# A change to a kernel

A Trainium2 kernel in raw Bass. Each change is traced through the code before it is run; then its result is given, and at the end why.

## The inputs

From the reference program:

~~~python
D_MODEL = 1024
BATCH = 1
SEQ = 256
DEPTH = 1
CHUNK = 64
D_RNN = 1280
H_RNN = 16
RNN_BLOCK = D_RNN // H_RNN
CONV_A = 4
LRU_C = 8.0
H_ATT = 16
HEAD_DIM = 64
D_ATT = H_ATT * HEAD_DIM
Q_BLOCK = 128
D_FF = 3 * D_MODEL
CONV_F = 3
N_BRANCH = 2
D_IN = 2 * D_RNN + 3 * D_ATT + H_ATT + N_BRANCH * D_MODEL
RMS_EPS = 1e-6
DEPTH_2 = 2
N_MIXERS = 2
N_A_LAYERS = (DEPTH_2 + 1) // 2
N_B_LAYERS = DEPTH_2 // 2
HGRN_EXPAND = 128
HGRN_HEADS = D_MODEL // HGRN_EXPAND
HGRN_FDIM = HGRN_HEADS * HGRN_EXPAND
HGRN_IDIM = D_MODEL // HGRN_HEADS
HGRN_CHUNK = 64
ATTN_HEADS = 8
ATTN_HEAD_DIM = D_MODEL // ATTN_HEADS
MOBA_BLOCK = 256
MOBA_TOPK = 3
MOBA_QCHUNK = 32
REL_BUCKETS = 32
REL_MAX_DISTANCE = 1024
D_FF_2 = -(-(8 * D_MODEL) // (3 * 256)) * 256
_drawn_inputs = setup_inputs
def setup_inputs(seed=0):
    out = dict(first_inputs(seed))
    for name, value in second_inputs(seed + 1).items():
        if name != "x":
            out[name + "_2"] = value
    return out
def setup_inputs(seed=0):
    import zlib
    import numpy as np
    out = dict(_drawn_inputs(seed))
    spreads = {}
    factors = {'b_rg_a': 8.0,
     'b_rg_x': 8.0,
     'b_merge': 8.0,
     'conv_f_b': 5.976,
     'norm_mix_2': 6.742,
     'norm_ffn_2': 4.567,
     'hgrn_lb_logits_2': 8.0,
     'hgrn_out_norm_2': 8.0,
     'final_norm_2': 2.832}
    for name, (base, spread) in spreads.items():
        noise = np.random.default_rng([zlib.crc32(name.encode()), seed]).standard_normal(out[name].shape)
        drawn = base * np.exp(spread * noise) if base else spread * noise
        out[name] = __import__('jax').numpy.asarray(drawn.astype(out[name].dtype))
    for name, factor in factors.items():
        out[name] = (out[name] * factor).astype(out[name].dtype)
    return out
~~~

## The kernel

This version passes the check below. Parts that the changes do not touch are left out, as marked.

~~~python
from contextlib import ExitStack
import concourse.bass as bass
from concourse import mybir
F32 = mybir.dt.float32
F32R = mybir.dt.float32r
I32 = mybir.dt.int32
ACT = mybir.ActivationFunctionType
ALU = mybir.AluOpType
AX = mybir.AxisListType
P = 128
S = 256
D = 1024
C = D // P
# ... lines 14 to 28 left out
APART = 5
GT = 5
GATE_ENDS = [7, 15, 21, 29, 35, 4 * 2 * GT]
PHASES = [("xa", R, R), ("v", C, C), ("gates", len(GATE_ENDS), 0), ("ga", R, R), ("qk", 2 * C, 2 * C), ("sa", C, C), ("sb", C, C),
          ("pb", C, C), ("pa", R, C), ("wo", C, C), ("up", 2 * F1, 2 * F1), ("down", F1, C),
# ... lines 34 to 36 left out
PART, TILE = {}, {}
# ... lines 38 to 55 left out
def build(nc, stream, par_d, x_d, wf_d, table_d, onehot_d, ident_d, mask_d, lmask_d, out_d):
    scr = nc.dram_tensor("bias_rows", [H_MOBA, P, EXT], F32, kind="Internal")
    row = nc.dram_tensor("bias_row", [H_MOBA, EXT], F32, kind="Internal")
    with ExitStack() as ctx:
        def sb(name, shape, dt=F32):
            return ctx.enter_context(nc.sbuf_tensor(name, shape, dt))
        def sem(name):
            return ctx.enter_context(nc.semaphore(name))
# ... lines 64 to 68 left out
        F = sb("work", [P, UNITS, S])
# ... lines 70 to 86 left out
        RSTD = F[:, 81, :]
        SQT, ACC, SQL = F[:, 24, :], F[:, 25, :], F[:, 26, :]
        M = F[:, 12:20, :]
        SQ, HT = F[:, 60:68, :], F[:, 32:40, :]
        RES = {"ffn": u_two[:, 0:APART, :, :], "n0": h_two[:, 0:APART, :, :]}
        BRANCH = {"ffn": u_two[:, APART:2 * APART, :, :], "n0": u_two[:, 0:APART, :, :]}
        BRANCH_SUM = F[:, 26, :]
        SQ_NEXT = F[:, 27, :]
        BY_ACT = {"post": 2, "post2": 1, "final": 1}
        APART_BEFORE = {"ffn": 0, "n0": APART}
# ... lines 97 to 132 left out
            h = 2 ** (l - 1)
            return units(u, 0, [[h, 2], [2 * h, C * P // (2 * h)], [1, h]])
        def block_decay(l, start, dims):
            u, o = BLOCK_DECAY[l]
            return units(u, o + start, dims)
        def decay_later(l):
            n = C * P >> l
            return block_decay(l, 1, [[n - 1, 2], [2, n // 2], [0, 2 ** l]])
        def decay_early(l):
            n = C * P >> l
            return block_decay(l, 0, [[n + 1, 2], [2, n // 2], [0, 2 ** l]])
        def compact(l):
            if l == 0:
                return units(U_PDC, 0, [[C * GRP + 1, 2], [2, C * GRP // 2], [1, 1]])
            h = 2 ** (l - 1)
            return units(U_PDC, h, [[C * GRP - h, 2], [2 * h, C * GRP // (2 * h)], [1, h]])
        def lev_before(l):
            return l if l <= TAKEN else TAKEN + 2 * (l - TAKEN)
        pd_spread = sem("pd_spread")
        H_REV, RSTD_REV = u_two[:, 2 * C:3 * C, :, 0:P], F[:, 51, 0:P]
        h_turned, rstd_turned = sem("h_turned"), sem("rstd_turned")
        FG_T, QR_T, KK_T, KR_T, QS_T, PD_T = (toks(x) for x in (FG, QR, KK, KR, QS, PD))
        MQ, MK, MV = F[:, 0:8, :], F[:, 8:16, :], F[:, 32:40, :]
        BIAS = flat(F[:, 68:80, :]).rearrange("p (h e) -> p h e", h=H_MOBA)
        def col(name, c=0):
            return par[:, COLS[name] + c:COLS[name] + c + 1]
        def both_gains(norm, c):
            e = 67 + C * list(APART_BEFORE).index(norm) + c
            return der[:, e:e + 1]
        def dcol(name, e):
            return par[:, bass.ds(e + COLS[name], 1)]
        D_SP, D_NSP, D_LB, D_1LB, D_T, D_E, D_EPS = 0, 10, 20, 28, 36, 46, 63
        touch = der[:, 62:63]
        RCOL = der[:, 64:66]
        landed = [sem(f"part_landed{i}") for i in range(RING)]
        hi_ready, lo_ready = sem("hi_ready"), sem("lo_ready")
        hi_half, lo_half = sem("first_half_hi"), sem("first_half_lo")
        part_done, evacuated = sem("part_done"), sem("evacuated")
        x_in = [sem(f"x_half_in{i}") for i in range(2)]
        par_in, gain_in, wf_in, tab_in, cst_in, x_back, lm_in, bias_in = (
            sem(n) for n in ("par_in", "first_gain_in", "wf_in", "table_in", "const_in", "x_back", "lmask_in", "bias_in"))
        row_out, ext_out, out_done = sem("bias_row_out"), sem("bias_rows_out"), sem("out_done")
        ones_ready = sem("ones_ready")
        sq_ready, stat_done, ms_log, rstd_ready = (
            sem(n) for n in ("square_ready", "stat_done", "mean_square_log", "rstd_ready"))
        ht_ready, hh_ready, hl_ready, x_ready = sem("h_ready"), sem("h_hi_ready"), sem("h_lo_ready"), sem("x_ready")
        post_t = sem("post_scaled")
        ext_mm, ext_ready = sem("bias_rows_made"), sem("bias_rows_ready")
        act_step, dve_step, pool_step = sem("act_step"), sem("dve_step"), sem("pool_step")
        der_ready, sp_ln, lb_exp = sem("derived_ready"), sem("softplus_ln"), sem("lb_exp")
        f_mm, f_ln, cum_ready, cumt_mm, cumt_ready, k_zero, cum_rows, qz_one = (
            sem(n) for n in ("f_mm", "f_ln", "cum_ready", "cum_t_mm", "cum_t_ready", "keys_zeroed", "cum_rows_in",
                             "queries_all_one"))
        tap_done, taps_done, xch_ready, xcl_ready = (
            sem(n) for n in ("tap_done", "taps_done", "xc_hi_ready", "xc_lo_ready"))
        gates_evac, ix_done, tanh_done, decay_done, gain_done, root_done, scan_done, ya_done, yah, yal = (
            sem(n) for n in ("gates_evac", "ix_done", "tanh_done", "decay_done", "gain_done", "root_done",
                             "scan_done", "ya_done", "ya_hi_ready", "ya_lo_ready"))
        s_mm, s_evac, mx_done, negmax, exp_done, rsum_done, p_ready, pt_mm, pt_copied, pv_mm, y_hi, y_lo = (
            sem(n) for n in ("scores_mm", "scores_evac", "max_done", "negmax_ready", "exp_done", "rsum_ready",
                             "probs_ready", "probs_t_mm", "probs_t_copied", "pv_mm", "y_hi_ready", "y_lo_ready"))
        merged, mh, ml = sem("merged"), sem("merged_hi"), sem("merged_lo")
        pair_free, gate_ready, uh_ready, ul_ready = (
            sem(n) for n in ("pair_free", "gate_ready", "u_hi_ready", "u_lo_ready"))
        f_ready, k_ready, bd_ready = sem("f_ready"), sem("k_ready"), sem("block_decay")
        pd_zero = sem("pd_zeroed")
        packed, k_up, q_up, lev_mm, lev_sel, px_copied = (
            sem(n) for n in ("keys_packed", "keys_decayed", "queries_decayed", "level_mm", "level_taken", "cross_copied"))
        pair_keys, q_early = sem("neighbour_keys"), sem("queries_early")
        o_mm, o_sq, o_sum, o_gated = sem("o_mm"), sem("o_squared"), sem("o_squares_added"), sem("o_gated")
        bias_masked = sem("bias_masked")
        acc_ready, col_log, col_ready = sem("squares_summed"), sem("column_log"), sem("column_rstd")
        u_conv, f_raw, q_ready, og_ready = sem("conv_tap_ready"), sem("forget_sigmoid"), sem("q_ready"), sem("og_ready")
        oh_hi, oh_lo = sem("o_hi_ready"), sem("o_lo_ready")
# ... lines 207 to 213 stand in the diff
            sem(n) for n in ("wf_split", "f_normed", "merge_gate_ready", "out_sent", "result_scaled"))
        low_out, half_added = sem("low_half_out"), sem("half_added")
        f_part = sem("forget_part_normed")
        square_done, b_done, gelu_done = (sem(n) for n in ("decay_squared", "b_done", "gelu_done"))
        gates_mm, cross_in = sem("gates_mm"), [sem(f"neighbours_in{g}") for g in range(2)]
        def gate_out(i):
            return bank[GATE_BANKS[i // 2]][:, i % 2 * S:i % 2 * S + S]
        block = ctx.enter_context(nc.Block())
        def token_bank(name, q, tok):
            return bank[(TILE[name] + 2 * q + tok) % BANKS]
        def lin(i, m, c):
            return c if isinstance(i, int) else i * m + c
        class Chain:
            def __init__(self, eng, s):
                self.eng, self.s, self.n = eng, s, 0
            def wait(self, ins):
                ins.then_inc(self.s, 1)
                self.n += 1
                self.eng.wait_ge(self.s, self.n)
        NORMS = {n: i for i, n in enumerate(["mix", "post", "ffn", "post2", "n0", "o", "f0", "n1", "f1", "final"])}
        X_SRC = {"ffn": (x_ready, 0), "n0": (x_ready, C), "f0": (x_ready, 2 * C), "n1": (evacuated, TILE["down1"]),
                 "f1": (evacuated, TILE["mo"]), "final": (evacuated, TILE["down2"])}
        PAIR_SUMS = ["mix", "ffn", "n0"]
        POOL_SUMS = ["post", "post2", "o", "f0", "n1", "f1", "final"]
        LAST_BY_ACT = ["post", "post2", "final"]
        NEXT = {"mix": "mix_pre", "ffn": "ffn_pre", "n0": "norm_mix", "f0": "norm_ffn", "n1": "norm_mix",
                "f1": "norm_ffn"}
        GAIN0 = {"mix": 0, "ffn": 0, "n0": 0, "f0": 0, "n1": C, "f1": C}
        PA_PARTS = [range((R * t - 1) // BLK + 1 if t else 0, (R * t + R - 1) // BLK + 1) for t in range(C)]
        SCANS = {}
        for t in range(R):
            SCANS.setdefault(H_FOX + 5 + 3 * t // 2, []).append(t)
        LOW_BEFORE, _n = {}, 0
        for name, n_tiles in (("pb", C), ("pa", C - 1), ("down", C - 1), ("up1", 2 * F2), ("down1", C - 1),
                              ("mqk", 2 * C - 2), ("up2", 2 * F2), ("down2", C - 1)):
            LOW_BEFORE[name] = _n
            _n += n_tiles
        HALVES = {"up1": 0, "up2": 2 * F2}
        RESULT = [(0, 1), (1, 2), (2, 4), (4, 6), (6, 8)]
        H_COUNT = {n: 8 * i for i, n in enumerate(["mix", "ffn", "n0", "f0", "n1", "f1"])}
        @block.sync
        def _(sp):
            sp.dma_start(par[:, 0:C], par_d[:, 0:C]).then_inc(gain_in, 16)
            for n in range(RING):
                if n < 2:
                    half = slice(n * C // 2, (n + 1) * C // 2)
                    sp.dma_start(X[:, half, :], x_d[:, half, :]).then_inc(x_in[n], 16)
                sp.dma_start(raw[:, n, :], stream[n]).then_inc(landed[n], 16)
            sp.dma_start(par[:, C:NCOL], par_d[:, C:NCOL]).then_inc(par_in, 16)
            loops = (PARTS - RING) // RING
            def load(i, c):
                sp.wait_ge(lo_ready, lin(i, RING, c) - RING + 1)
                src = (stream[bass.ds(lin(i, RING, c), 1), :, :].rearrange("o p f -> p (o f)")
                       if not isinstance(i, int) else stream[c])
                sp.dma_start(raw[:, c % RING, :], src).then_inc(landed[c % RING], 16)
            with sp.Fori(1, 1 + loops) as i:
                for c in range(RING):
                    load(i, c)
            for c in range(RING * (1 + loops), PARTS):
                load(0, c)
            for n in range(0, len(RESULT), 2):
                a, e = RESULT[n]
                sp.wait_ge(ht_ready, n + 1)
                sp.dma_start(out_d[:, a:e, :], HT[:, a:e, :]).then_inc(out_sent, 16)
            sp.wait_ge(out_sent, 16 * ((len(RESULT) + 1) // 2))
        @block.scalar
        def _(act):
            A = nc.scalar.activation
            def hi(i, m, c):
                if isinstance(i, int) and c >= PARTS:
                    return
                slot = c % RING
                act.wait_ge(landed[slot], lin(i, 16 * m // RING, 16 * (c // RING + 1)))
                A(w_hi[:, slot, :], raw[:, slot, :], ACT.Copy).then_inc(hi_ready, 1)
# ... lines 288 to 297 left out
            def rms(norm, columns=False):
                act.wait_ge(stat_done, NORMS[norm] + 1)
# ... lines 300 to 302 left out
                A(RSTD, bank[4][:, 0:S], ACT.Ln, scale=1.0 / D, bias=eps).then_inc(ms_log, 1)
                act.wait_ge(ms_log, NORMS[norm] + 1)
                A(RSTD, RSTD, ACT.Exp, scale=-0.5).then_inc(rstd_ready, 1)
# ... lines 306 to 313 left out
            def branch_high(norm, c):
                A(BRANCH[norm][:, c, 0, :], M[:, c, :], ACT.Copy, scale=both_gains(norm, c)).then_inc(branch_hi, 1)
            def split(norm, c):
# ... lines 317 to 323 left out
                if norm in ("ffn", "n0", "f0"):
# ... lines 325 to 491 left out
            for t in range(C):
                multiplied(PART["wo"] + t)
                if t == 0:
                    norm_tables()
                if t == C - 2:
                    A(SQ_NEXT, out_of(TILE["wo"] + t), ACT.Square).then_inc(next_sq, 1)
                if t == C - 1:
                    A(SQL, out_of(TILE["wo"] + t), ACT.Square).then_inc(last_sq, 1)
                A(M[:, t, :], out_of(TILE["wo"] + t), ACT.Copy).then_inc(evacuated, 1)
                if t == C - 1:
                    rms("post")
                hi(0, 0, PART["wo"] + t + HI_AHEAD)
# ... lines 504 to 506 left out
                if 1 <= t <= APART:
                    residual_high("ffn", t - 1)
                    act.wait_ge(evacuated, TILE["wo"] + t)
# ... lines 510 to 540 left out
            for j in range(F1):
                multiplied(PART["down"] + j)
                if j == F1 - 1:
                    A(SQL, out_of(TILE["down"] + j // 3), ACT.Square).then_inc(last_sq, 1)
                    act.wait_ge(evacuated, TILE["down"] + j // 3)
                    A(M[:, j // 3, :], out_of(TILE["down"] + j // 3), ACT.Copy).then_inc(evacuated, 1)
                elif j % 3 == 2:
                    low_half(TILE["down"] + j // 3)
                if j == 0:
                    norm_tables()
                if j == F1 - 1:
                    rms("post2")
                hi(0, 0, PART["down"] + j + HI_AHEAD)
# ... lines 554 to 558 left out
                if j % 3 == 1 and c < APART:
                    residual_high("n0", c)
                if j in (F1 - 3, F1 - 2):
                    act.wait_ge(evacuated, TILE["down"] + APART)
                    for c in range(3) if j == F1 - 3 else range(3, APART):
                        branch_high("n0", c)
            for c in range(C):
                split("n0", c)
            multiplied(PART["hf"])
            hi(0, 0, PART["hf"] + HI_AHEAD)
            rms("n0")
# ... lines 570 to 722 left out
                hi(0, 0, PART["down2"] + j + HI_AHEAD)
                if j == 3 * C - 4:
                    norm_tables()
                if j % 3 == 2:
                    c = j // 3
                    act.wait_ge(evacuated, TILE["down2"] + c + 1)
                    if c == C - 1:
                        A(SQL, X[:, c, :], ACT.Square).then_inc(last_sq, 1)
                    A(HT[:, c, :], X[:, c, :], ACT.Copy, scale=col("final", c)).then_inc(fin_scaled, 1)
            rms("final")
            for n in range(1, len(RESULT), 2):
                a, e = RESULT[n]
                act.wait_ge(ht_ready, n + 1)
                act.dma_start(out_d[:, a:e, :], HT[:, a:e, :]).then_inc(out_done, 16)
            act.wait_ge(out_done, 16 * (len(RESULT) // 2))
        @block.vector
        def _(dve):
            v = nc.vector
            chain = Chain(dve, dve_step)
            def lo(i, m, c):
                if isinstance(i, int) and c >= PARTS:
                    return
                slot = c % RING
                dve.wait_ge(hi_ready, lin(i, m, c + 1))
                v.tensor_tensor(w_lo[:, slot, :], raw[:, slot, :], w_hi[:, slot, :].bitcast(F32),
                                ALU.subtract).then_inc(lo_ready, 1)
            def lo_halves(c):
                for a, e, ready, s in ((0, BLK * P // 2, hi_half, lo_half), (BLK * P // 2, BLK * P, hi_ready, lo_ready)):
                    dve.wait_ge(ready, c + 1)
                    v.tensor_tensor(w_lo[:, c, a:e], raw[:, c, a:e], w_hi[:, c, a:e].bitcast(F32),
                                    ALU.subtract).then_inc(s, 1)
            def multiplied(c, i=0, m=0):
                dve.wait_ge(part_done, lin(i, m, c + 1))
            def out_of(t):
                return bank[t % BANKS][:, 0:S]
            def step(name, j):
                lo(0, 0, PART[name] + j + LO_AHEAD)
            def columns(n):
                dve.wait_ge(col_mm, n)
                v.tensor_copy(RCOL, bank[4][:, S:S + 2]).then_inc(col_ready, 1)
            def rstd(norm):
                dve.wait_ge(rstd_ready, NORMS[norm] + 1)
            def h_low(norm, c):
                dve.wait_ge(hh_ready, H_COUNT[norm] + c + 1)
                v.scalar_tensor_tensor(out=h_lo[:, c, :], in0=X[:, c, :], scalar=col(NEXT[norm], GAIN0[norm] + c),
                                       in1=h_hi[:, c, :].bitcast(F32), op0=ALU.mult,
                                       op1=ALU.subtract).then_inc(hl_ready, 1)
            def whole(dst, name, t, low=LOW):
                dve.wait_ge(low_out, LOW_BEFORE[name] + t + 1)
                return v.tensor_tensor(dst, out_of(TILE[name] + t), low[:, (TILE[name] + t) % BANKS, :], ALU.add)
            def residual_low(norm, c):
                dve.wait_ge(res_hi, APART_BEFORE[norm] + c + 1)
                v.scalar_tensor_tensor(out=RES[norm][:, c, 1, :], in0=X[:, c, :], scalar=col(NEXT[norm], GAIN0[norm] + c),
                                       in1=RES[norm][:, c, 0, :].bitcast(F32), op0=ALU.mult,
                                       op1=ALU.subtract).then_inc(res_lo, 1)
            def branch_low(norm, c):
                dve.wait_ge(branch_hi, APART_BEFORE[norm] + c + 1)
                v.scalar_tensor_tensor(out=BRANCH[norm][:, c, 1, :], in0=M[:, c, :], scalar=both_gains(norm, c),
                                       in1=BRANCH[norm][:, c, 0, :].bitcast(F32), op0=ALU.mult,
                                       op1=ALU.subtract).then_inc(branch_lo, 1)
            def rooted_branch(norm):
                dve.wait_ge(branch_mm, list(APART_BEFORE).index(norm) + 1)
                v.tensor_tensor(BRANCH_SUM, bank[6][:, 0:S], RSTD, ALU.mult).then_inc(branch_sum, 1)
            def with_branch(norm, t):
                n = list(APART_BEFORE).index(norm)
                dve.wait_ge(branch_sum, 2 * n + 1)
                v.tensor_tensor(BRANCH_SUM, out_of(t), BRANCH_SUM, ALU.add).then_inc(branch_sum, 1)
                dve.wait_ge(branch_sum, 2 * n + 2)
            def normed(dst, t):
                v.tensor_tensor(dst, out_of(t), RSTD, ALU.mult).then_inc(evacuated, 1)
            def add_normed(norm, gain, n0, after):
                rstd(norm)
                def scaled(c, n):
                    dve.wait_ge(evacuated, TILE["wo" if norm == "post" else "down"] + c + n)
# ... lines 797 to 803 stand in the diff
                added(0)
                scaled(1, 1)
# ... lines 806 to 812 stand in the diff
                    h_low(after, c)
                h_low(after, C - 1)
                rooted_branch(after)
            v.memset(der[:, D_EPS - 1:D_EPS + 1], EPS).then_inc(der_ready, 1)
            v.memset(ones[:, :], 1.0).then_inc(ones_ready, 1)
            dve.wait_ge(gain_in, 16)
            for c in range(C):
                h_low("mix", c)
                if c % 4 == 3:
                    lo_halves(c // 4)
            lo(0, 0, 2)
            step("xa", 0)
            step("xa", 1)
            step("xa", 2)
            rstd("mix")
            dve.wait_ge(par_in, 16)
            def stage_parameters():
                l0, l1 = (par[:, COLS["lb"] + C * r:COLS["lb"] + C * r + C] for r in range(2))
                chain.wait(v.tensor_tensor(der[:, D_LB:D_LB + C], l0, l1, ALU.max))
                for r, l in enumerate((l0, l1)):
                    v.tensor_tensor(der[:, D_E + C * r:D_E + C * r + C], l, der[:, D_LB:D_LB + C],
                                    ALU.subtract).then_inc(der_ready, 1)
            def forget_weights():
                dve.wait_ge(wf_in, 16)
                w = wf[:, :].rearrange("p (c o f) -> p c o f", c=C, o=1)
                v.tensor_copy(WF_TWO[:, :, 0:2, :], w.to_broadcast([P, C, 2, H_FOX])).then_inc(wf_split, 1)
                dve.wait_ge(wf_split, 1)
                v.tensor_tensor(WF_TWO[:, :, 2:3, :], w, WF_TWO[:, :, 0:1, :].bitcast(F32),
                                ALU.subtract).then_inc(wf_split, 1)
            def taps(p):
                pair = (2 * p, 2 * p + 1)
                for j in (1, 2, 3):
                    for t in pair:
                        if j == 1:
                            dve.wait_ge(xc_tap, t + 1)
                        else:
                            dve.wait_ge(tap_step, 4 * p + 2 * (j - 2) + t % 2 + 1)
                        ins = v.scalar_tensor_tensor(out=XC[:, t, j:S], in0=XA[:, t, 0:S - j],
                                                     scalar=col("conv_w", (3 - j) * R + t), in1=XC[:, t, j:S],
                                                     op0=ALU.mult, op1=ALU.add)
                        ins.then_inc(taps_done if j == 3 else tap_step, 1)
            for p in range(R // 2):
                for t in (2 * p, 2 * p + 1):
                    multiplied(PART["xa"] + t)
                    normed(XA[:, t, :], TILE["xa"] + t)
                if p >= 1:
                    lo(0, 0, 2 * p + 5)
                if p == 2:
                    forget_weights()
                if p == 3:
                    columns(1)
                if p >= 1:
                    taps(p - 1)
                if 2 * p + 2 < R:
                    lo(0, 0, 2 * p + 6)
            def parameters():
                lam = par[:, COLS["lam"]:COLS["lam"] + R]
                dve.wait_ge(sp_ln, 1)
                chain.wait(v.tensor_scalar(der[:, D_NSP:D_NSP + R], lam, -1.0, 0.0, ALU.mult, ALU.max))
                chain.wait(v.tensor_tensor(der[:, D_SP:D_SP + R], der[:, D_SP:D_SP + R], der[:, D_NSP:D_NSP + R],
                                           ALU.add))
                chain.wait(v.tensor_scalar(der[:, D_NSP:D_NSP + R], der[:, D_SP:D_SP + R], -LRU_C, None, ALU.mult))
                v.tensor_scalar(der[:, D_SP:D_SP + R], der[:, D_SP:D_SP + R], LRU_C, None,
                                ALU.mult).then_inc(der_ready, 1)
                dve.wait_ge(lb_exp, 2)
                e0, e1 = (der[:, D_E + C * r:D_E + C * r + C] for r in range(2))
                chain.wait(v.tensor_tensor(e1, e0, e1, ALU.add))
                chain.wait(v.reciprocal(e1, e1))
                chain.wait(v.tensor_tensor(der[:, D_LB:D_LB + C], e0, e1, ALU.mult))
                v.tensor_scalar(der[:, D_1LB:D_1LB + C], der[:, D_LB:D_LB + C], -1.0, 1.0, ALU.mult,
                                ALU.add).then_inc(der_ready, 1)
            def forget_sums():
                dve.wait_ge(f_ln, 1)
                z, az = att_s[0:H_FOX, 0, 0:S], att_s[0:H_FOX, 1, 0:S]
# ... lines 887 to 890 left out
            for n in range(C):
                if n >= 1:
                    step("v", n)
                if n == 0:
                    dve.wait_ge(f_mm, 1)
                    for k in range(2):
                        rows = slice(32 * k, 32 * k + H_FOX)
                        v.tensor_tensor(att_s[0:H_FOX, k, 0:S], bank[7][rows, 0:S], RSTD[rows, :],
# ... lines 899 to 906 left out
            for n in range(len(GATE_ENDS)):
# ... lines 908 to 910 left out
                if n == 1:
                    for k, (post, pre) in enumerate((("mix_post", "ffn_pre"), ("ffn_post", "norm_mix"))):
                        a, b, e = COLS[post], COLS[pre], 67 + C * k
# ... lines 914 to 968 left out
            for s in range(4 * C):
# ... lines 970 to 982 left out
                elif s % 2:
                    for o in (0, DH_FOX):
                        rows = slice(o, o + DH_FOX)
                        ins = v.tensor_tensor(KZ[o // DH_FOX][rows, t, :], out_of(TILE["qk"] + s)[rows, :], RSTD[rows, :],
                                              ALU.mult)
                    ins.then_inc(evacuated, 1)
                else:
                    for o in (0, DH_FOX):
                        rows = slice(o, o + DH_FOX)
                        ins = v.scalar_tensor_tensor(out=QZ[o // DH_FOX][rows, t, :], in0=out_of(TILE["qk"] + s)[rows, :],
                                                     scalar=DH_FOX ** -0.5, in1=RSTD[rows, :], op0=ALU.mult,
# ... lines 994 to 1027 left out
            for t in range(C):
                step("wo", t)
                if t == 1:
                    dve.wait_ge(x_back, 16)
                if 1 <= t <= APART:
                    residual_low("ffn", t - 1)
                    branch_low("ffn", t - 1)
            add_normed("post", "mix_post", 0, "ffn")
            def up_evict(i, p):
                for j in (2 * p, 2 * p + 1):
                    multiplied(PART["up"] + j, i, 4)
                    if isinstance(i, int) and j == 0:
                        with_branch("ffn", TILE["up"])
                        v.tensor_tensor(UB[:, j, :], BRANCH_SUM, RSTD, ALU.mult).then_inc(evacuated, 1)
# ... lines 1042 to 1074 left out
            for j in range(F1):
                if j >= 1:
                    step("down", j)
# ... lines 1078 to 1083 left out
                if j % 3 == 2 and t < C - 1:
                    dve.wait_ge(low_out, LOW_BEFORE["down"] + t + 1)
                    v.tensor_tensor(M[:, t, :], out_of(TILE["down"] + t), LOW[:, (TILE["down"] + t) % BANKS, :],
                                    ALU.add).then_inc(evacuated, 1)
                if j % 3 == 1 and t < APART:
                    residual_low("n0", t)
                if j in (F1 - 3, F1 - 2):
                    for c in range(3) if j == F1 - 3 else range(3, APART):
                        branch_low("n0", c)
            add_normed("post2", "ffn_post", C, "n0")
# ... lines 1094 to 1100 left out
            def normed_halves(dst, c, t):
                src = out_of(t)
                if t == TILE["hf"]:
                    with_branch("n0", t)
                    src = BRANCH_SUM
                v.tensor_tensor(dst[:, 0, c, :], src[:, 0:P], RSTD[:, 0:P], ALU.mult)
                v.tensor_tensor(dst[:, 1, c, ::-1], src[:, P:S], RSTD[:, P:S], ALU.mult).then_inc(evacuated, 1)
            step("hf", 0)
            step("hf", 1)
            rstd("n0")
# ... lines 1111 to 1218 left out
            for t in range(C):
                multiplied(PART["ho"] + t)
                normed(M[:, t, :], TILE["ho"] + t)
# ... lines 1222 to 1228 left out
                v.tensor_tensor(X[:, t, :], X[:, t, :], M[:, t, :], ALU.add).then_inc(x_ready, 1)
# ... lines 1230 to 1249 left out
            def swiglu(name, norm, pairs0):
# ... lines 1251 to 1253 left out
                def pair_tile(i, j, ahead=LO_AHEAD):
# ... lines 1255 to 1263 left out
                    v.tensor_tensor(dst, dst, RSTD, ALU.mult).then_inc(evacuated, 1)
# ... lines 1265 to 1287 left out
            for s in range(2 * C):
# ... lines 1289 to 1295 left out
                if s < 2 * C - 2:
                    chain.wait(whole(dst, "mqk", s))
                    v.tensor_tensor(dst, dst, RSTD, ALU.mult).then_inc(evacuated, 1)
# ... lines 1299 to 1314 left out
            for a, e in RESULT:
                dve.wait_ge(fin_scaled, e)
                root = RSTD.rearrange("p (o t) -> p o t", o=1).to_broadcast([P, e - a, S])
                v.tensor_tensor(HT[:, a:e, :], HT[:, a:e, :], root, ALU.mult).then_inc(ht_ready, 1)
        @block.gpsimd
        def _(pool):
# ... lines 1321 to 1326 left out
                    if c == 3:
                        pool.wait_ge(pair_sum, 5 * PAIR_SUMS.index(norm) + 2)
                        g.tensor_tensor(SQ[:, 3, :], SQ[:, 3, :], SQ[:, 1, :], ALU.add).then_inc(pair_sum, 1)
            pool.wait_ge(x_in[1], 16)
            pool.dma_start(onehot, onehot_d).then_inc(tab_in, 16)
            pool.dma_start(table, table_d).then_inc(tab_in, 16)
            pool.dma_start(wf[:, :], wf_d).then_inc(wf_in, 16)
            pool.dma_start(ident[:, :], ident_d).then_inc(cst_in, 16)
            pool.dma_start(mask[:, :], mask_d).then_inc(cst_in, 16)
            pair_sums("mix")
            for t in range(R):
                pool.wait_ge(xch_ready, t + 1)
                g.tensor_tensor(u_lo[:, t, :], XC[:, t, :], u_hi[:, t, :].bitcast(F32),
                                ALU.subtract).then_inc(xcl_ready, 1)
                if t % GT in (GT - 3, GT - 1):
                    pool.wait_ge(xcl_ready, t + 1)
                    n = R + (GT - 2) * (t // GT)
                    rows = slice(HALF, P) if t % GT == GT - 3 else slice(0, HALF)
                    pool.dma_start(u_two[rows, n:n + GT - 2, :, :],
                                   u_two[rows, t - GT + 3:t + 1, :, :]).then_inc(cross_in[t // GT], 16)
                if t == 5:
                    pool.wait_ge(ext_ready, 1)
                    pool.dma_start(bass.AP(tensor=row, offset=0, ap=[[EXT, H_MOBA], [1, EXT]]), ext).then_inc(row_out, 16)
            pool.wait_ge(hh_ready, C)
            pool.wait_ge(hl_ready, C)
            for k in KZ:
                g.memset(k, 0.0).then_inc(k_zero, 1)
            for q in QZ:
                g.memset(q, 1.0).then_inc(qz_one, 1)
            pool.wait_ge(k_zero, 2)
            pool.wait_ge(cum_ready, 1)
            for o in range(2):
                pool.dma_start(CUM_ROW[o], ncum[o:H_FOX:2, :]).then_inc(cum_rows, 16)
            for t in range(R):
                pool.wait_ge(gates_evac, t + 1 + GT * (t // GT))
                pool.wait_ge(xcl_ready, R)
                pool.wait_ge(lo_ready, PART["gates"] + LO_AHEAD + 2 + t // 2)
                g.tensor_tensor(IG[:, t, :], IG[:, t, :], XC[:, t, :], ALU.mult).then_inc(ix_done, 1)
            for t in range(R):
                pool.wait_ge(decay_done, t + 1)
                if t >= 2:
                    pool.wait_ge(gain_done, t - 1)
                g.tensor_tensor(ASQ[:, t % 2, :], RG[:, t, :], RG[:, t, :], ALU.mult).then_inc(square_done, 1)
                pool.wait_ge(evacuated, TILE["ga"] + t + 1)
                g.tensor_tensor(GA[:, t, :], GA[:, t, :], RSTD, ALU.mult).then_inc(ga_normed, 1)
            pool.wait_ge(root_done, 1)
            for t in range(R + 2):
                if t < R:
                    g.tensor_tensor(IG[:, t, :], IG[:, t, :], XC[:, t, :], ALU.mult).then_inc(b_done, 1)
                if t >= 2:
                    pool.wait_ge(scan_done, t - 1)
                    pool.wait_ge(gelu_done, 1)
                    g.tensor_tensor(GA[:, t - 2, :], GA[:, t - 2, :], XC[:, t - 2, :], ALU.mult).then_inc(ya_done, 1)
            pool.wait_ge(row_out, 16)
            pool.dma_start(bass.AP(tensor=scr, offset=0, ap=[[P * EXT, H_MOBA], [EXT, P], [1, EXT]]),
                           bass.AP(tensor=row, offset=0, ap=[[EXT, H_MOBA], [0, P], [1, EXT]])).then_inc(ext_out, 16)
            pool.wait_ge(merged, C)
            pool.dma_start(X, x_d).then_inc(x_back, 16)
            pool.dma_start(LM, lmask_d).then_inc(lm_in, 16)
            pool.wait_ge(ml, C)
            g.memset(PD, 0.0).then_inc(pd_zero, 1)
            g.memset(PDC, 0.0).then_inc(pd_zero, 1)
            for pair in range(2):
                g.memset(PB[:, pair, 0:1], 0.0).then_inc(pair_free, 1)
            def squares(norm, src, count, n0):
                N = C - BY_ACT.get(norm, 0)
                for c in range(N):
                    pool.wait_ge(count, n0 + c + 1)
                    if c == 0:
                        chain.wait(g.tensor_tensor(ACC, src[:, c, :], src[:, c, :], ALU.mult))
                    else:
                        chain.wait(g.tensor_tensor(SQT, src[:, c, :], src[:, c, :], ALU.mult))
                        ins = g.tensor_tensor(ACC, ACC, SQT, ALU.add)
                        if c < N - 1:
# ... lines 1401 to 1406 stand in the diff
                g.tensor_tensor(PB[:, pair, :], GB[:, pair, :], YB[:, 2 * pair + 1, :], ALU.mult).then_inc(pair_free, 1)
                pool.wait_ge(pair_free, lin(i, 2, 2 + pairs0 + pair + 1))
                dst_h, dst_l = u_hi[:, bass.ds(i * 2 + pair, 1), :], u_lo[:, bass.ds(i * 2 + pair, 1), :]
                g.tensor_copy(dst_h, PB[:, pair:pair + 1, :]).then_inc(uh_ready, 1)
                pool.wait_ge(uh_ready, lin(i, 2, pairs0 + pair + 1))
                g.tensor_tensor(dst_l, PB[:, pair:pair + 1, :], dst_h.bitcast(F32), ALU.subtract).then_inc(ul_ready, 1)
            def swiglu(name, pairs0):
                with pool.Fori(0, F2 // 2) as i:
# ... lines 1415 to 1420 stand in the diff
            n = F1 - 2
            pool.wait_ge(gate_ready, n + 1)
            pool.wait_ge(taps_done, R + 2 * n + 2)
            g.tensor_tensor(PB[:, 0, :], GB[:, 0, :], YB[:, 1, :], ALU.mult).then_inc(pair_free, 1)
            pool.wait_ge(pair_free, 2 + n + 1)
            g.tensor_copy(u_hi[:, n, :], PB[:, 0, :]).then_inc(uh_ready, 1)
# ... lines 1427 to 1432 stand in the diff
            pool.wait_ge(rstd_ready, NORMS["n0"] + 1)
            g.tensor_copy(RSTD_REV, RSTD[:, P:S][:, ::-1]).then_inc(rstd_turned, 1)
            pool.wait_ge(o_sq, 2)
            g.tensor_tensor(ACC, SQ[:, 0, :], SQ[:, 1, :], ALU.add).then_inc(o_sum, 1)
            for c in range(2, C):
                pool.wait_ge(o_sq, c + 1)
                pool.wait_ge(o_sum, c - 1)
                g.tensor_tensor(ACC, ACC, SQ[:, c, :], ALU.add).then_inc(acc_ready if c == C - 1 else o_sum, 1)
            pool.wait_ge(sq_ready, C * len(PAIR_SUMS) + 2)
            g.tensor_tensor(ACC, SQ[:, 0, :], SQ[:, 1, :], ALU.add).then_inc(o_sum, 1)
            for c in range(2, C):
                pool.wait_ge(sq_ready, C * len(PAIR_SUMS) + c + 1)
                pool.wait_ge(o_sum, C - 2 + c - 1)
                g.tensor_tensor(ACC, ACC, SQ[:, c, :], ALU.add).then_inc(acc_ready if c == C - 1 else o_sum, 1)
            swiglu("up1", F1)
            pool.wait_ge(ext_out, 16)
            for j, (a, e) in enumerate([(0, P), (P, EXT)]):
                pool.dma_start(BIAS[:, :, a:e], bass.AP(tensor=scr, offset=255 - P * j,
                               ap=[[EXT - 1, P], [P * EXT, H_MOBA], [1, e - a]])).then_inc(bias_in, 16)
            squares("n1", X, *X_SRC["n1"])
            squares("f1", X, *X_SRC["f1"])
            swiglu("up2", F1 + F2)
            squares("final", X, *X_SRC["final"])
        @block.tensor
        def _(pe):
            mm = nc.tensor.matmul
            def three(t, slot, b, r_two, start, stop, wide=False):
                s = slice(b * P, (b + 1) * P)
                if wide:
                    pair, own = bank[t % BANKS][:, :], bank[t % BANKS][:, 0:S]
                    both = r_two.rearrange("p z t -> p (z t)")
                    if not stop:
                        mm(pair, w_hi[:, slot, s], both, start=start, stop=False)
                    last = mm(own, w_lo[:, slot, s], r_two[:, 0, :], start=False, stop=False)
                    if stop:
                        last = mm(pair, w_hi[:, slot, s], both, start=False, stop=True)
                    return last
                out = bank[t % BANKS][:, 0:S] if isinstance(t, int) else t
                mm(out, w_hi[:, slot, s], r_two[:, 0, :], start=start, stop=False)
                mm(out, w_hi[:, slot, s], r_two[:, 1, :], start=False, stop=False)
                return mm(out, w_lo[:, slot, s], r_two[:, 0, :], start=False, stop=stop)
            def free_bank(i, m, t):
                if t >= BANKS or not isinstance(i, int):
                    pe.wait_ge(evacuated, lin(i, m, t - BANKS + 1))
            def tile(i, c, t, x_two=h_two, low=None, n0=0, blocks=range(BLK), wide=False):
                if blocks[0] == 0:
                    if isinstance(i, int) and c < 2:
                        pe.wait_ge(lo_half, c + 1)
                    else:
                        pe.wait_ge(lo_ready, lin(i, 4, c + 1))
                    free_bank(i, 4, t)
                for b in blocks:
                    if b == BLK // 2 and isinstance(i, int) and c < 2:
                        pe.wait_ge(lo_ready, c + 1)
                    if low is not None:
                        pe.wait_ge(low, n0 + b + 1)
                    last = three(t, c % RING, b, x_two[:, b, :, :], b == 0, b == BLK - 1, wide)
                if blocks[-1] == BLK - 1:
                    last.then_inc(part_done, 1)
            def tiles(c, t, n, x_two=h_two, wide=False):
                with pe.Fori(0, n // 4) as i:
                    for j in range(4):
                        tile(i, c + j, t + j, x_two, wide=wide)
            def stat(norm, columns=False):
                pe.wait_ge(acc_ready, POOL_SUMS.index(norm) + 1)
                last = mm(bank[4][:, 0:S], ones[:, :], ACC, start=True, stop=norm not in LAST_BY_ACT)
                if norm == "post":
                    pe.wait_ge(next_sq, 1)
                    mm(bank[4][:, 0:S], ones[:, :], SQ_NEXT, start=False, stop=False)
                if norm in LAST_BY_ACT:
                    pe.wait_ge(last_sq, LAST_BY_ACT.index(norm) + 1)
                    last = mm(bank[4][:, 0:S], ones[:, :], SQL, start=False, stop=True)
                if columns:
                    for tok in range(2):
                        last = mm(bank[4][:, S + tok:S + tok + 1], ACC[:, tok * P:(tok + 1) * P], ones[:, 0:1],
# ... lines 1508 to 1517 left out
            def columns(norm):
                pe.wait_ge(rstd_ready, NORMS[norm] + 1)
                if norm == "n0":
                    pe.wait_ge(rstd_turned, 1)
                for tok in range(2):
                    row = RSTD_REV[0:1, :] if tok and norm == "n0" else RSTD[0:1, tok * P:(tok + 1) * P]
                    last = mm(bank[4][:, S + tok:S + tok + 1], row, ones[0:1, 0:1], start=True, stop=True)
                last.then_inc(col_mm, 1)
            def after_norm(norm, name, n, wide=False):
# ... lines 1527 to 1546 left out
                tiles(c + 4, t + 4, n - 4, wide=wide)
            def sum_apart(norm, name, post):
                c, t, n0 = PART[name], TILE[name], APART_BEFORE[norm]
                pe.wait_ge(lo_ready, c + 1)
                free_bank(0, 0, t)
                stat(post)
                for b in range(APART):
                    pe.wait_ge(res_lo, n0 + b + 1)
                    last = three(t, c % RING, b, RES[norm][:, b, :, :], b == 0, False)
                last.then_inc(res_mm, 1)
                for b in range(APART):
                    pe.wait_ge(branch_lo, n0 + b + 1)
                    last = three(bank[6][:, 0:S], c % RING, b, BRANCH[norm][:, b, :, :], b == 0, b == APART - 1)
                last.then_inc(branch_mm, 1)
            def after_branch(norm, name, n):
# ... lines 1562 to 1567 left out
                for b in range(BLK):
                    pe.wait_ge(hl_ready, H_COUNT[norm] + b + 1)
                    for j in range(1 if b < APART else 0, 3):
# ... lines 1571 to 1577 left out
                tiles(c + 4, t + 4, n - 4)
            def token_part(name, p, low=None, n0=0, rev=False):
# ... lines 1580 to 1583 left out
                for j in range(2):
                    b = 2 * (p % 4) + j
                    f = slice(j * 4 * P, (j + 1) * 4 * P)
                    if low is not None:
                        pe.wait_ge(low, n0 + b + 1)
# ... lines 1589 to 1595 left out
            def down(name, KT, n0):
                for j in range(24):
# ... lines 1598 to 1601 left out
                    for b in range(min(BLK, KT - BLK * (j % 3))):
                        k = BLK * (j % 3) + b
                        if j < 3:
                            pe.wait_ge(ul_ready, n0 + k + 1)
# ... lines 1606 to 1663 left out
            tiles(PART["ga"], TILE["ga"], 8)
# ... lines 1665 to 1717 left out
            tiles(PART["sb"], TILE["sb"], C)
            pe.wait_ge(y_lo, C)
            tiles(PART["pb"], TILE["pb"], C, u_two, wide=True)
# ... lines 1721 to 1733 left out
            tile(0, PART["wo"], TILE["wo"], low=ml)
            for t in range(1, C):
                tile(0, PART["wo"] + t, TILE["wo"] + t)
            sum_apart("ffn", "up", "post")
            after_branch("ffn", "up", 2 * F1)
            down("down", F1, 0)
            sum_apart("n0", "hf", "post2")
            after_branch("n0", "hf", 2 * C)
            columns("n0")
# ... lines 1743 to 1840 left out
            down("down1", F2, F1)
# ... lines 1842 to 1880 left out
            down("down2", F2, F1 + F2)
# ... lines 1882 to 1992 left out
~~~

## The check

Each version is built for the chip and then run in the instruction-level simulator with its race detector on. The run must end, and the outputs must be finite and agree with the reference within bounds. A version can fail by a data race, a semaphore race, a deadlock, NaN or inf, wrong values, a read of memory that it has not written, or a refusal by the build. The simulator fills memory that was never written with NaN and refuses most reads of bytes that still belong to an earlier tile.

## Change 1, to the kernel above

~~~diff
--- before.py
+++ after.py
@@ -207,7 +207,7 @@
         tap_step, col_mm, ga_normed = sem("tap_step"), sem("column_mm"), sem("ga_normed")
         both_ready, res_hi, res_lo, branch_hi, branch_lo = (
             sem(n) for n in ("both_gains", "residual_hi", "residual_lo", "branch_hi", "branch_lo"))
-        next_sq = sem("last_square_but_one")
+        next_sq, post_late = sem("last_square_but_one"), sem("post_scaled_late")
         res_mm, branch_mm, branch_sum = sem("residual_multiplied"), sem("branch_multiplied"), sem("branch_rooted")
         last_sq, pair_sum, xc_tap = sem("last_square"), sem("squares_paired"), sem("xc_tap_ready")
         wf_split, f_normed, sg_ready, out_sent, fin_scaled = (
@@ -797,7 +797,10 @@
                     root = RSTD.rearrange("p (o t) -> p o t", o=1).to_broadcast([P, n, S])
                     v.tensor_tensor(M[:, c:c + n, :], M[:, c:c + n, :], root, ALU.mult).then_inc(post_t, n)
                 def added(c):
-                    dve.wait_ge(post_t, n0 + c + 1)
+                    if c < C // 2:
+                        dve.wait_ge(post_t, n0 // 2 + c + 1)
+                    else:
+                        dve.wait_ge(post_late, n0 // 2 + c - C // 2 + 1)
                     v.scalar_tensor_tensor(out=X[:, c, :], in0=M[:, c, :], scalar=col(gain, c), in1=X[:, c, :],
                                            op0=ALU.mult, op1=ALU.add).then_inc(x_ready, 1)
                 scaled(0, 1)
@@ -806,7 +809,8 @@
                 h_low(after, 0)
                 added(1)
                 for c in range(2, C, 2):
-                    scaled(c, 2)
+                    if c < C // 2:
+                        scaled(c, 2)
                     h_low(after, c - 1)
                     added(c)
                     added(c + 1)
@@ -1401,6 +1405,12 @@
                             chain.wait(ins)
                         else:
                             ins.then_inc(acc_ready, 1)
+            def late_scaled(norm, tiles):
+                pool.wait_ge(evacuated, tiles + C)
+                pool.wait_ge(rstd_ready, NORMS[norm] + 1)
+                pool.wait_ge(branch_lo, APART * (1 if norm == "post" else 2))
+                for c in range(C // 2, C):
+                    g.tensor_tensor(M[:, c, :], M[:, c, :], RSTD, ALU.mult).then_inc(post_late, 1)
             def products(i, pair, pairs0, tiles_ready, t0):
                 pool.wait_ge(gate_ready, lin(i, 2, pairs0 + pair + 1))
                 pool.wait_ge(tiles_ready, lin(i, 4, t0 + 2 * pair + 2))
@@ -1415,6 +1425,7 @@
                     for pair in range(2):
                         products(i, pair, pairs0, evacuated, TILE[name])
             squares("post", M, evacuated, TILE["wo"])
+            late_scaled("post", TILE["wo"])
             with pool.Fori(0, F1 // 2 - 1) as i:
                 for pair in range(2):
                     products(i, pair, 0, taps_done, R)
@@ -1427,6 +1438,7 @@
             pool.wait_ge(uh_ready, n + 1)
             g.tensor_tensor(u_lo[:, n, :], PB[:, 0, :], u_hi[:, n, :].bitcast(F32), ALU.subtract).then_inc(ul_ready, 1)
             squares("post2", M, evacuated, TILE["down"])
+            late_scaled("post2", TILE["down"])
             pool.wait_ge(hl_ready, H_COUNT["n0"] + C)
             for c in range(C):
                 g.tensor_copy(H_REV[:, c, :, :], h_two[:, c, :, P:S][:, :, ::-1]).then_inc(h_turned, 1)
~~~

### Trace

1. Hunks in order.
 - Semaphores: `post_late` is added beside `next_sq`.
 - `added(c)` on the Vector queue: tiles 0..3 wait `post_t` at `n0 // 2 + c + 1`; tiles 4..7 wait `post_late` at `n0 // 2 + c - 3`.
 - The `range(2, C, 2)` loop: `scaled(c, 2)` stays only for c = 2.
 - GpSimd: new `late_scaled`, which waits on `evacuated`, `rstd_ready` and `branch_lo`, then scales `M[:, 4..7, :]` by `RSTD` in place.
 - Two calls, after `squares("post", ...)` and after `squares("post2", ...)`.

2. Semaphore budget and names. The printed declarations come to roughly 140 including the ring; some declarations are left out. The Trainium skill's overview gives 256 semaphores per core, of which some are reserved, and one more is a small step. `post_late` is declared in the enclosing build scope and is the only new name besides the function. `tiles` as a parameter of `late_scaled` is local and hides nothing on the GpSimd side.

3. Counts on `post_t`. Per norm, `scaled(0, 1)`, `scaled(1, 1)` and `scaled(2, 2)` add 1 + 1 + 2 = 4.
 - For "post" (n0 = 0), `added(0..3)` wait 1, 2, 3, 4; the totals before them are 1, 2, 4, 4.
 - For "post2" (n0 = C = 8, so `n0 // 2` = 4) they wait 5, 6, 7, 8; the totals are 5, 6, 8, 8.
 Each wait is met by the intended increment. No other printed line waits on `post_t`.

4. Counts on `post_late`. The GpSimd loop runs c = 4, 5, 6, 7 and adds one each, so 1..4 for "post" and 5..8 for "post2". `added(4)` waits 0 + 4 - 4 + 1 = 1 and `added(7)` waits 4; the second time 5 and 8. Could the eight GpSimd cores make a count early? The increment fires on the instruction's completion, which joins all eight, so the Vector read of `M[:, c, :]` follows the landed write. One engine is the only incrementer.

5. Does the GpSimd write start on complete input? `pool.wait_ge(evacuated, tiles + C)` is TILE + 8.
 - For "wo", the Scalar engine writes all eight tiles with `A(M[:, t, :], ...).then_inc(evacuated, 1)`.
 - For "down", tiles 0..6 come from the Vector queue, and tile 7 from the Scalar queue after `act.wait_ge(evacuated, TILE["down"] + j // 3)`, that is TILE + 7.
 So +8 means all eight. The same value was the final threshold of the removed `scaled(6, 2)`, whose wait was `+ c + n` = 8. Later increments from the Vector queue lie beyond `added(7)`, which is behind `post_late`, so they cannot stand in for the eighth.

6. Other readers of the unscaled tiles. APART = 5, so `branch_high` and `branch_low` read `M[:, 0..4, :]`, and tile 4 falls inside the GpSimd range. Is that read closed? `branch_low` waits `branch_hi` and increments `branch_lo`; `late_scaled` waits `APART * 1` = 5 for "post" and 10 for "post2".
 - For "post", t = 1..5 issues c = 0..4, giving 5.
 - For "post2", `range(3)` and `range(3, APART)` give five more.
 `branch_lo` at 5 or 10 includes c = 4, the Vector queue being strict FIFO. The Scalar read of tile 4 precedes `branch_hi`, hence `branch_lo`. The wait is exact, not one short.

7. GpSimd's own reads of `M` in `squares`. N = 6 for "post" and 7 for "post2", so tiles 4, 5 and, for "post2", 6 are read. Each product into `SQT` goes through `chain.wait`, which waits for completion. Only the final `ACC` addition is unwaited, and it touches units 24 and 25, while `M` is units 12..19. Squares of the remaining tiles are taken by the Scalar engine from PSUM (`out_of(...)`), not from `M`.

8. `RSTD`. It is written by `rms` with Ln and then Exp; the increment of `rstd_ready` is on the Exp, and the GpSimd wait is `NORMS[norm] + 1`. Can the next `rms` overwrite `RSTD` while GpSimd still reads? The next norms are "ffn" and "n0", and `X_SRC` ties them to `x_ready`. The eight `X` tiles need `added(4..7)`, each behind `post_late`. A mean square over all of D therefore follows the last GpSimd read. The inside of `after_branch`'s statistic is left out, but its result needs all eight tiles. `rooted_branch` only reads `RSTD`.

9. Next writes to `M[:, 4..7, :]`. The "down" evacuations on the Vector queue come after `added(7)` in that queue, and `added` waited for GpSimd. The Scalar copy into tile 7 comes after `evacuated` from those evacuations. The Vector `scaled(2, 2)` covers tiles 2 and 3, disjoint from GpSimd's 4..7.

10. Waits that left with the removed `scaled(4, 2)` and `scaled(6, 2)`: the Vector queue no longer waits `evacuated` at +6 and +8 itself. Its reads of tiles 4..7 now wait for `post_late`, whose producer waited for +8. Nothing else printed on that queue needs the lost thresholds earlier.

11. Cycles of waits.
 - "post": GpSimd finishes `squares`, which gives `acc_ready`. TensorE's `stat` takes it with `next_sq` and `last_sq`, and the Scalar `rms` gives `rstd_ready`.
 - `branch_lo` 5 comes before `add_normed` on the Vector queue, so it does not depend on `post_late`.
 - GpSimd's next work, `products`, needs `gate_ready` and later tiles, which come after `x_ready` anyway.
 - "post2": the following `hl_ready` wait needs `h_low` after `added`, and `post_late` is issued before that wait.
 Delay in the queue does not close a loop.

12. Operand legality. `M[:, c, :]` and `RSTD` are fp32 slices of `work` in SBUF, [128, 256] each; no PSUM operand reaches GpSimd. The Trainium skill's GPSIMD page has each core work on its own 16 partitions for `tensor_tensor`, so the in-place product crosses no core. Contention with the Vector port costs time only. The product of the same two fp32 values is unchanged in kind.

13. Weighing. The riskiest new access is the GpSimd write of `M[:, 4, :]`, which the branch split also reads; `pool.wait_ge(branch_lo, APART * ...)` closes it. The `RSTD` overwrite is closed through `x_ready`. The counts match on both trips, and no cycle appears. The remaining doubt lies in left-out users of `post_t`. The forecast is that the version passes.

Verdict before the run: it passes the check (chance of passing: 91 in 100).

### Result

The version passed the check.

## Why change 1 passed

A near version failed with a data race:

~~~text
RaceCondition: Single-core race (core 0)
WRITE(work) without proper synchronization with prior op READ(work) which is DVE instruction #440, but this WRITE is only synchronized with DVE instructions through #438.
[cut]
~~~

From that version to this one:

~~~diff
--- before.py
+++ after.py
@@ -1409,4 +1409,5 @@
                 pool.wait_ge(evacuated, tiles + C)
                 pool.wait_ge(rstd_ready, NORMS[norm] + 1)
+                pool.wait_ge(branch_lo, APART * (1 if norm == "post" else 2))
                 for c in range(C // 2, C):
                     g.tensor_tensor(M[:, c, :], M[:, c, :], RSTD, ALU.mult).then_inc(post_late, 1)
~~~

The place most likely to break is GpSimd's in-place write of `M[:, 4, :]`. `late_scaled` covers tiles 4..7, while `branch_low` covers tiles 0..4 because `APART` is 5, so tile 4 belongs to both. In the kernel before the change the scaling ran on the Vector queue, behind `branch_low` in issue order. On GpSimd that order and the Vector queue's own waits on `post_t`, which stood between the two, are gone, and a semaphore must supply the order.

The near version waited only on `evacuated` and `rstd_ready`. The first shows that tile 4 was written, the second that the statistic is ready; neither is incremented by `branch_low`, which still reads raw `M`. Its run reported a WRITE to `work` not synchronized with a READ by DVE instruction #440, "only synchronized with DVE instructions through #438". The pair is likely GpSimd's write of tile 4 and `branch_low("ffn", 4)`; the message names neither tile nor writer.

`pool.wait_ge(branch_lo, APART * (1 if norm == "post" else 2))` closes it. `branch_low` increments `branch_lo` on completion, five times per norm, so the thresholds 5 and 10 include c = 4. The Scalar read in `branch_high` precedes `branch_hi`, on which `branch_low` waits. The deciding rule comes from the message and the code: a wait orders only what precedes the increments it counts.

On a chip. No chip run of this version is shown, and a pass in the simulator leaves that open.

The trace in hindsight. The forecast was right. Step 6 decided it: tile 4 is shared, and the thresholds 5 and 10 count its `branch_low`. The counts recompute: `post_t` reaches 4 and 8, `post_late` waits run 1..4 and 5..8, and the `evacuated` threshold is TILE + 8. Step 2's semaphore total and step 8's `RSTD` argument partly rested on left-out lines, as did the remaining doubt in step 13 over unseen users of `post_t`; the pass settles these for the simulator only.

To carry over. When an in-place update moves from one engine's queue to another's, list every earlier reader of the same tiles, partial overlaps included, and check that the new queue waits on a semaphore incremented by those reads, by later compute on the same queue, or by work that itself waited for them, with the count that includes the last overlapping tile.
